# A change to a kernel

A Trainium2 kernel in raw Bass. Each change is traced through the code before it is run; then its result is given, and at the end why.

## The inputs

From the reference program:

~~~python
D_MODEL = 1024
BATCH = 1
SEQ = 256
DEPTH = 2
GRID_W = 64
CTX_LEN = 256
N_MIXERS = 3
N_MOD = 9
FFN_DIM = 2816
EPS = 1e-6
HYENA_ORDER = 2
HYENA_SHORT_K = 3
HYENA_EMB = 33
HYENA_BANDS = (HYENA_EMB - 1) // 2
HYENA_FILTER_HIDDEN = 64
HYENA_FAST_DECAY = 0.3
HYENA_SLOW_DECAY = 1.5
HYENA_DECAY_TARGET = 1e-2
SSM_INNER = 2 * D_MODEL
SSM_HEAD_DIM = 64
SSM_HEADS = SSM_INNER // SSM_HEAD_DIM
SSM_GROUPS = 8
HEADS_PER_GROUP = SSM_HEADS // SSM_GROUPS
SSM_STATE = 128
SSM_CONV_K = 3
SSM_CHUNK = 128
SSM_BC_DIM = SSM_GROUPS * SSM_STATE
SSM_CONV_DIM = SSM_INNER + 2 * SSM_BC_DIM
SSM_IN_DIM = SSM_INNER + SSM_CONV_DIM + 2 * SSM_HEADS
MLA_HEADS = 16
MLA_NOPE = 64
MLA_ROPE = 32
MLA_V = 64
MLA_Q_RANK = 768
MLA_KV_RANK = 256
MLA_QK = MLA_NOPE + MLA_ROPE
MLA_SCALE = MLA_QK ** -0.5
MLA_DOWN = MLA_Q_RANK + MLA_KV_RANK + MLA_ROPE
ROPE_AXIS = MLA_ROPE // 2
ROPE_BASE = 10000.0
Q_BLOCK = 128
N_HYENA = (DEPTH + N_MIXERS - 1) // N_MIXERS
N_MLA = DEPTH // N_MIXERS
~~~

The reference program's inputs, by name, type and shape:

~~~text
x: float32 [1, 256, 1024]
c: float32 [1, 1024]
ctx: float32 [1, 256, 1024]
c_ctx: float32 [1024]
ada_w: float32 [2, 1024, 9216]
ada_b: float32 [2, 9216]
ffn_in: float32 [2, 2, 1024, 5632]
ffn_out: float32 [2, 2, 2816, 1024]
hy_in_w: float32 [1, 1024, 3072]
hy_in_b: float32 [1, 3072]
hy_conv_w: float32 [1, 3, 3072]
hy_conv_b: float32 [1, 3072]
hy_pos_w1: float32 [1, 33, 64]
hy_pos_b1: float32 [1, 64]
hy_freq: float32 [1, 64]
hy_pos_w2: float32 [1, 64, 64]
hy_pos_b2: float32 [1, 64]
hy_pos_w3: float32 [1, 64, 4096]
hy_bias: float32 [1, 2, 1024]
hy_out_w: float32 [1, 1024, 1024]
hy_out_b: float32 [1, 1024]
mb_in_w: float32 [1, 1024, 6208]
mb_conv_w: float32 [1, 3, 4096]
mb_conv_b: float32 [1, 4096]
mb_dt_bias: float32 [1, 2, 32]
mb_A_log: float32 [1, 2, 32]
mb_D: float32 [1, 32]
mb_norm_w: float32 [1, 2048]
mb_out_w: float32 [1, 2048, 1024]
mla_w_down: float32 [0, 1024, 1056]
mla_q_norm: float32 [0, 768]
mla_w_uq: float32 [0, 768, 1536]
mla_kv_norm: float32 [0, 256]
mla_w_ukv: float32 [0, 256, 2048]
mla_w_o: float32 [0, 1024, 1024]
final_norm_w: float32 [1024]
~~~

## The kernel

This version passes the check below. Parts that the changes do not touch are left out, as marked.

~~~python
from contextlib import ExitStack, contextmanager
import concourse.bass as bass
from concourse import mybir
F32 = mybir.dt.float32
F32R = mybir.dt.float32r
ALU = mybir.AluOpType
ACT = mybir.ActivationFunctionType
AX = mybir.AxisListType
P = 128
D = 1024
DT = D // P
L = 256
NT = 2 * L
FFN = 2816
FT = FFN // P
INNER = 2048
IT = INNER // P
# ... lines 18 to 21 left out
CONVT = 32
MB_IN = 6208
EPS = 1e-6
CW = 2048
MODT = 9 * DT
# ... lines 27 to 45 left out
V_MB_CW = 272
V_MB_CB = 368
V_MB_NORM = 400
V_FINAL = 416
# ... lines 50 to 58 left out
        self.eng, self.sem, self.base, self.n = eng, sem, 0, 0
# ... lines 60 to 87 left out
        for name, add in (("w", w), ("q", q), ("h", h), ("gate", gate),
                          ("conv", conv), ("zf", zf), ("norm", norm)):
            plan[name] += add
def build(nc, t, out, kscr, afscr, cscr):
# ... lines 92 to 121 left out
    MBOUT = Place(plan, w=8, h=DT)
    plan_ffn("11")
    plan_norm("fin", 0)
    with ExitStack() as ctx:
        top = [16512]
        def at(name, shape, dt, offset):
            return nc.alloc_sbuf_tensor_at(name, shape, dt, offset=offset)
# ... lines 129 to 138 left out
        def sem(name):
            return ctx.enter_context(nc.semaphore(name))
        KB = 1024
        hT = sb("hT", [DT, NT])
        o_xh = room(16 * KB)
        o_xl = room(16 * KB)
        assert o_xl == o_xh + 16 * KB
        xhl = at("xhl", [P, 2, DT, NT], F32R, o_xh)
        xh, xl = xhl[:, 0], xhl[:, 1]
        xt = at("xt", [P, DT, NT], F32, o_xl)
# ... lines 149 to 156 stand in the diff
        dft = at("dft", [P, 1280], F32, big + 20 * KB)
        dfh = at("dfh", [P, 1280], F32R, big + 25 * KB)
        dfl = at("dfl", [P, 1280], F32R, big + 30 * KB)
        cst = at("cst", [2 * DT, P], F32, big + 35 * KB)
        scp = at("scp", [P, DT, 32], F32, big + 36 * KB)
        cT = at("cT", [P, 2 * DT], F32, big + 37 * KB)
        kev = at("kev", [P, 512], F32, big + 38 * KB)
        w3 = at("w3", [P, 2 * D], F32, big + 40 * KB)
        hpk = at("hpk", [P, HPK], F32, big + 48 * KB)
        decay = at("decay", [P, 2, D], F32, big + 56 * KB)
        feh = [at(f"feh{i}", [P, 2, 2, 512], F32R, o) for i, o in enumerate((o_xl, big + 64 * KB))]
        fel = [at(f"fel{i}", [P, 2, 2, 512], F32R, o) for i, o in enumerate((o_xl + 8 * KB, big + 72 * KB))]
        hsm = at("hsm", [P, 5, L], F32, big + 80 * KB)
        xb = at("xb", [P, 2, 24, L], F32, big)
# ... lines 171 to 178 stand in the diff
        mwh1 = at("mwh1", [P, CW], F32R, big + 32 * KB)
        o_raw = top[0]
        raw = [sb(f"raw{i}", [CW]) for i in range(2)]
        o_w = room(32 * KB)
        ada_k = raw + [at(f"ada_k{i}", [P, CW], F32, o) for i, o in enumerate(
            (o_w, o_w + 16 * KB, o_xh, o_xh + 8 * KB, o_w + 8 * KB, o_w + 24 * KB))]
        wh = [at(f"wh{i}", [P, CW], F32R, o_w + i * 8 * KB) for i in range(2)]
        wl = [at(f"wl{i}", [P, CW], F32R, o_w + (2 + i) * 8 * KB) for i in range(2)]
# ... lines 187 to 189 left out
        def core(name, cols, parts=P):
# ... lines 191 to 202 left out
        tt = [sb(f"tt{i}", [NT]) for i in range(4)]
# ... lines 204 to 206 left out
        pp = [sb(f"pp{i}", [NT]) for i in range(2)]
        csx = tt[0:2] + pp + [at(f"csx{i}", [P, 2 * L], F32, o_raw + (MBOUT.w + 1) % 2 * 8 * KB + 2 * i * KB)
                             for i in range(4)]
        tapv = pp + tt[2:4]
        ppn = pp + tt[0:2]
        inverse = at("inverse", [P, 4, P], F32, o_tt + 8 * KB)
        mirror = [at(f"mirror{i}", [P, 4, L], F32, big + (72 + 4 * i) * KB) for i in range(2)]
        odd = [at(f"odd{i}", [P, 4, P], F32, big + (80 + 2 * i) * KB) for i in range(2)]
# ... lines 215 to 227 left out
        mods = [sb(f"mods{i}", [MODT, 2]) for i in range(2)]
# ... lines 229 to 238 left out
        bank = [banks[i // 2][:, i % 2, :] for i in range(8)]
# ... lines 240 to 242 left out
        w_used = sem("w_used")
# ... lines 244 to 261 left out
        h_done = sem("h_done")
# ... lines 263 to 281 left out
        dve_own = sem("dve_own")
# ... lines 283 to 287 left out
        s_par = sem("s_par")
        s_set = sem("s_set")
        sc_done = sem("sc_done")
        hid_mm = sem("hid_mm")
        hid_arg = sem("hid_arg")
        hid_sin = sem("hid_sin")
# ... lines 294 to 299 stand in the diff
        spec_out = sem("spec_out")
        spec_st = [sem(f"spec_st{i}") for i in range(2)]
        spec_ld = sem("spec_ld")
        hy_ready = sem("hy_ready")
        hy_half = sem("hy_half")
        y_hi = sem("y_hi")
# ... lines 306 to 376 left out
        def _(sp):
# ... lines 378 to 395 left out
            def ada_stream(pl, order, src, cols, ada_pl, loads, pieces, every, bases):
                begin(pl)
                for j, chunk in enumerate(order):
# ... lines 399 to 403 left out
                    if j == 1:
                        if pl.w:
                            sp.wait_ge(w_used, pl.w)
# ... lines 407 to 431 left out
            for k in range(DT):
                if k == 2:
                    sp.dma_start(hT[:], rows(t["x_t"])).then_inc(s_x, 16)
# ... lines 435 to 461 left out
            sp.wait_ge(w_lo, MBOUT.w - 1)
# ... lines 463 to 465 left out
            sp.wait_ge(w_used, ZP.w + 8)
# ... lines 467 to 481 left out
            for j in range(1, DT):
                sp.wait_ge(w_lo, MBOUT.w - 1 + j)
# ... lines 484 to 498 left out
        def _(act):
            def split_hi(n, cols, r_slot, r_uses, w_free):
                act.wait_ge(raw_in[r_slot], r_uses * 16)
                if w_free is not None and w_free > 0:
                    act.wait_ge(w_used, w_free)
                return act.activation(wh[n % 2][:, 0:cols], raw[r_slot][:, 0:cols], ACT.Copy).then_inc(w_hi, 1)
# ... lines 505 to 508 left out
            def hi_tile(q, uses, dst, src=None):
                act.wait_ge(p_ready, uses)
                act.activation(dst, src if src is not None else pp[q % 2][:, :], ACT.Copy).then_inc(p_hi, 1)
            def root(key, n=NT):
# ... lines 513 to 515 left out
                act.activation(rs[:, 0:j], bank[7][:, 0:j], ACT.Sqrt, bias=eps[:, 0:1],
                               scale=1.0 / D).then_inc(rms_done, 1)
# ... lines 518 to 539 left out
            def ffn(key, layer, k0, ada, after, n=NT):
                pi, po = ffn_in[key], ffn_out[key]
# ... lines 542 to 547 left out
                def pair(i, last):
                    act.wait_ge(w_used, i * 2 + (pi.w + 1))
                    act.wait_ge(p_ready, i * 2 + pi.q)
                    if n == L:
                        for u in range(2):
                            act.activation(tt[2 + u][:, 0:n], bank[u][:, n:2 * n], ACT.Copy).then_inc(half_in, 1)
                        if last:
                            split_hi(po.w, OUT_COLS, po.raw % 2, po.raw // 2 + 1, po.w - 1)
                        else:
                            next_hi(pi, i, 0, 2, ahead=2)
                        for u in range(2):
                            act.wait_ge(half_sum, i * 2 + u + 1)
                            act.activation(tt[u][:, 0:n], tt[2 + u][:, 0:n], ACT.Silu).then_inc(gate_ready, 1)
                        act.wait_ge(w_used, i * 2 + (pi.w + 2))
                        for u in range(2):
                            act.activation(acc[:, u * n:u * n + n], bank[2 + u][:, n:2 * n], ACT.Copy).then_inc(half_in, 1)
                        if last:
                            next_hi(po, 0, 0, 4, OUT_COLS)
                        else:
                            next_hi(pi, i, 0, 2, ahead=3)
                    else:
                        for u in range(2):
                            act.activation(tt[u][:, 0:n], bank[u][:, 0:n], ACT.Silu).then_inc(gate_ready, 1)
                        if last:
                            split_hi(po.w, OUT_COLS, po.raw % 2, po.raw // 2 + 1, po.w - 1)
# ... lines 573 to 575 left out
                    for u in range(2):
                        hi_tile(pi.q + u, i * 2 + (pi.q + u + 1), gh[:, i * 2 + u, 0:n], pp[(pi.q + u) % 2][:, 0:n])
                for i in range(FT // 2):
                    pair(i, i == FT // 2 - 1)
                act.wait_ge(p_ready, pi.q + FT)
                if n == NT:
                    next_hi(po, 0, 0, 4, OUT_COLS)
                act.activation(rs[:, 8:9], eps[:], ACT.Sqrt)
                def mpair(i, last):
                    for um in range(2):
                        for half in range(2):
                            u = um * 2 + half
                            if not (last and um):
# ... lines 589 to 594 stand in the diff
                            act.activation(ost[:, m, :], hT[:, m, 0:L], ACT.Copy,
                                           scale=vecs[:, V_FINAL + m:V_FINAL + m + 1]).then_inc(fin_s, 1)
                        if key in FOLLOWS:
# ... lines 598 to 603 stand in the diff
                                         scale=mods[layer][:, DT * (k0 + 1) + k, g:g + 1])
                ins.then_inc(xs_done, 1)
            def square(pl, i, um, n):
                if n == NT and i * 2 + um == DT - 1:
                    act.wait_ge(h_lat, pl.h // DT)
                    act.wait_ge(acc_done, pl.h + DT - 2)
                    act.activation(tt[1][:, 0:L], hT[:, DT - 1, 0:L], ACT.Square).then_inc(sq_lat, 1)
                    act.wait_ge(h_done, pl.h + DT)
                    act.activation(tt[1][:, L:NT], hT[:, DT - 1, L:NT], ACT.Square).then_inc(sq_done, 1)
                    return
                act.wait_ge(h_done, i * 2 + (pl.h + um + 1))
                act.wait_ge(acc_done, i * 2 + (pl.h + um - 1))
                act.activation(tt[um][:, 0:n], hT[:, i * 2 + um, 0:n], ACT.Square).then_inc(sq_done, 1)
# ... lines 617 to 628 left out
            act.activation(rs[:, 17:18], eps[:], ACT.Copy).then_inc(z_free, 3)
            act.activation(rs[:, 18:19], eps[:], ACT.Copy).then_inc(cv_silu, 2)
            for layer in range(2):
                act.wait_ge(hid_arg, layer + 1)
                act.activation(hsm[:, 1 if layer == 0 else 4, :], hsm[:, 0, :], ACT.Sin).then_inc(hid_sin, 1)
            act.wait_ge(s_dft, 32)
            act.activation(dfh[:], dft[:], ACT.Copy).then_inc(dft_hi, 1)
            def squares(m0, m1):
                if m0 == 0:
                    act.wait_ge(s_x, 16)
                for m in range(m0, m1):
                    if m >= 2:
                        act.wait_ge(acc_done, m - 1)
                    act.activation(tt[m % 2][:], hT[:, m, :], ACT.Square).then_inc(sq_done, 1)
# ... lines 643 to 647 left out
            def spectra(unit, k0, k1):
                if unit > 1 and k0 == 0:
                    act.wait_ge(spec_st[unit % 2], 16)
                for kt in range(k0, k1):
                    x = unit * 5 + kt
                    act.wait_ge(spec_mm, x + 1)
                    act.activation(kst[unit % 2][:, kt, :], bank[4 + x % 2][:], ACT.Identity,
                                   scale=mask0 if kt == 2 else 1.0).then_inc(spec_out, 1)
# ... lines 656 to 691 left out
            def turned_hi(conv, j0, j1):
                for j in range(j0, j1):
                    act.wait_ge(vt_t, conv * 8 + j + 1)
                    act.activation(xh[:, TURN[j], :], bank[turn_bank(conv, j)][:], ACT.Copy).then_inc(vt_hi, 1)
            def hy_in_pair(i, last):
                for u in range(2):
# ... lines 698 to 704 left out
                    if last and u == 1:
# ... lines 706 to 708 left out
                        act.wait_ge(w_used, HYDFT.w - 1)
                        act.activation(wh[0][:, 0:1024], raw[0][:, 0:1024], ACT.Copy).then_inc(w_hi, 2)
                    elif i or u:
                        next_hi(HYIN, i, u, 2)
                    act.wait_ge(w_used, i * 2 + (HYIN.w + u + 1))
# ... lines 714 to 722 left out
            def odd_part(y):
# ... lines 724 to 726 left out
                act.activation(odd[y % 2][:].rearrange("p a n -> p (a n)"), bank[5][:], ACT.Copy).then_inc(odd_out, 1)
# ... lines 728 to 735 left out
            act.activation(wh[HYOUT.w % 2][:, 1024:CW], raw[HYOUT.raw % 2][:, 1024:CW], ACT.Copy).then_inc(out_hi, 1)
# ... lines 737 to 741 left out
            def y_high(k):
                act.wait_ge(inv_out, 7 if k < 4 else 8 + (k - 4) // 2)
                act.activation(xh[:, k, :], hyu[:, 8 + k, :], ACT.Copy).then_inc(y_hi, 1)
            for h in range(2):
                act.wait_ge(odd_mm, 8 + h)
                act.activation(odd[1][:, 2 * h:2 * h + 2, :].rearrange("p a n -> p (a n)"), bank[LAST_BACK[2 * h][0]][:, 0:L],
                               ACT.Copy).then_inc(odd_out, 1)
# ... lines 749 to 770 left out
            def conv_chunk(pl, j, split, dst, n, t0):
                u, first = j % 2, pl.conv - 3
                act.wait_ge(w_used, pl.w + j + 1)
                for s in range(2):
                    m = j * 2 + s
                    act.wait_ge(cv_silu, first + m + 1)
                    act.activation(tt[t0 + s][:, 0:n], bank[2 * u + s][:, 0:n], ACT.Identity,
                                   bias=vecs[:, V_MB_CB + first + m:V_MB_CB + first + m + 1],
                                   scale=vecs[:, V_MB_CW + CONVT + first + m:V_MB_CW + CONVT + first + m + 1]).then_inc(cv_in, 1)
                split()
                for s in range(2):
                    m = j * 2 + s
                    act.wait_ge(conv_free, pl.conv + m + 1)
                    act.activation(dst(m), tt[t0 + s][:, 0:n] if n == L else
                                   tt[t0 + s][:].rearrange("p (a n) -> p a n", a=2), ACT.Silu).then_inc(cv_silu, 1)
# ... lines 786 to 791 left out
            act.wait_ge(w_used, DTP.w + 1)
# ... lines 793 to 795 left out
            act.activation(tt[1][64:128, :], tt[0][64:128, :], ACT.Exp, scale=-1.0).then_inc(dt_e, 1)
# ... lines 797 to 800 left out
            for j in range(8):
                act.wait_ge(w_used, ZP.w + j + 1)
# ... lines 803 to 816 left out
            for b in range(4):
# ... lines 818 to 821 left out
                act.activation(btok[:, b // 2, (b % 2) * 512:(b % 2) * 512 + 512], bank[6 + b % 2][:],
                               ACT.Copy).then_inc(tb_out, 1)
            act.wait_ge(raw_in[MBOUT.raw % 2], 16 * (MBOUT.raw // 2 + 1))
            act.activation(mwh[:], raw[MBOUT.raw % 2][:], ACT.Copy).then_inc(w_hi, 1)
            def state_out(g):
                act.wait_ge(st_mm, g + 1)
                act.activation(ssb[:, :, g * 256:g * 256 + 256], bank[4 + g % 2][:].rearrange("p (a n) -> p a n", a=2),
                               ACT.Copy).then_inc(st_out, 1)
# ... lines 830 to 838 left out
            def d_x(g):
                act.wait_ge(tr_mm, 8 + 2 * (g // 2) + 2)
                for m in (2 * g, 2 * g + 1):
                    act.activation(xb[:, 0, m, :], xb[:, 0, m, :], ACT.Copy, scale=dcol[:, m:m + 1]).then_inc(dx_done, 1)
# ... lines 843 to 866 left out
            def group_roots(g0, g1):
                act.wait_ge(g_sum, g1)
                act.activation(rs[:, 2 * g0:2 * g1], group_sums(g0)[:, 2 * g0:2 * g1], ACT.Sqrt, bias=eps[:, 0:1],
                               scale=1.0 / L).then_inc(g_rms, 1)
            group_roots(0, GROUPS - 1)
            act.wait_ge(tr_mm, 8)
            act.wait_ge(raw_in[(MBOUT.raw + 1) % 2], 16 * ((MBOUT.raw + 1) // 2 + 1))
            act.activation(mwh1[:], raw[(MBOUT.raw + 1) % 2][:], ACT.Copy).then_inc(w_hi, 1)
            square_y(GROUPS)
            for g in range(GROUPS):
                act.wait_ge(p_ready, MBN.q + g + 1)
                act.activation(ynh[:, 2 * g:2 * g + 2, :].rearrange("p a n -> p (a n)"), ppn[g % 4][:],
                               ACT.Copy).then_inc(p_hi, 1)
                if g == 0:
                    group_roots(GROUPS - 1, GROUPS)
            act.wait_ge(head_mm, HEADS)
# ... lines 883 to 888 stand in the diff
                if j == 6:
                    chunk_hi(ffn_in["11"], 0)
            ffn("11", 1, 6, False, None, L)
            root("fin", L)
            out_v = out.rearrange("p (k n) -> p k n", k=DT)
            for c in (1, 3):
# ... lines 895 to 897 left out
        def _(dve):
            own = Chain(dve, dve_own)
            def split_lo(n_slot, count, cols, r_slot):
                dve.wait_ge(w_hi, count)
                dve.tensor_tensor(wl[n_slot][:, 0:cols], raw[r_slot][:, 0:cols],
                                  wh[n_slot][:, 0:cols].bitcast(F32), ALU.subtract).then_inc(w_lo, 1)
            def next_lo(pl, i, u, per, cols=CW):
                split_lo((pl.w + u + 1) % 2, i * per + (pl.w + u + 2), cols, (pl.raw + u + 1) % 2)
            def ada_weigh(n, pieces, c_ctx, bases, free=3):
                if bases:
                    dve.wait_ge(cb_in, 16 * bases)
                for i in range(2):
                    layer, m = ada_place(2 * n + i)
                    dve.wait_ge(ada_in[i], 16 * (n + 1))
                    half = 0.5 if m // DT in (2, 8) else 1.0
                    own(dve.scalar_tensor_tensor(banks[free][:].rearrange("p a n -> p (a n)"), pieces[i][:], half, cb0[:],
                                                 ALU.mult, ALU.mult, accum_out=mods[layer][:, m, 0:1]))
                    dve.scalar_tensor_tensor(pieces[i][:], pieces[i][:], half, c_ctx[:], ALU.mult, ALU.mult,
                                             accum_out=mods[layer][:, m, 1:2]).then_inc(ada_av, 1)
                layer, m = ada_place(2 * n)
                dve.wait_ge(ada_av, 2 * n + 2)
                x = mods[layer][:, m:m + 2, :]
                own(dve.tensor_tensor(x, x, vecs[:, V_ADA + MODT * layer + m:V_ADA + MODT * layer + m + 2].unsqueeze(2)
                                      .to_broadcast([P, 2, 2]), ALU.add))
# ... lines 922 to 930 left out
            def norm(key, layer, k0, w, n=NT):
# ... lines 932 to 944 left out
                def scaled(k):
                    if key in SCALED:
                        dve.wait_ge(xs_done, SCALED[key] * DT + k + 1)
                        if k == 0:
                            dve.tensor_tensor(xt[:, 0, 0:L], xs[:, 0, 0:L], bank[7][:, 0:L], ALU.mult).then_inc(xt_lat, 1)
                            dve.tensor_tensor(xt[:, 0, L:NT], xs[:, 0, L:NT], bank[7][:, L:NT], ALU.mult).then_inc(p_ready, 1)
# ... lines 951 to 953 left out
                    for g in range(n // L):
                        tok = slice(g * L, g * L + L)
                        ins = dve.scalar_tensor_tensor(xt[:, k, tok], hT[:, k, tok], m[:, DT * (k0 + 1) + k, g:g + 1],
# ... lines 957 to 960 left out
                def low(k, parts=range(n // L)):
# ... lines 962 to 965 left out
                    for g in parts:
                        tok = slice(g * L, g * L + L)
                        ins = dve.scalar_tensor_tensor(xl[:, k, tok], xt[:, k, tok], m[:, DT * k0 + k, g:g + 1],
                                                       xh[:, k, tok].bitcast(F32), ALU.add, ALU.subtract)
# ... lines 970 to 972 left out
                    low(0, (0,))
                    scaled(1)
                    low(0, (1,))
                for k in range(1 if halves else 0, DT):
                    if k + 1 < DT:
# ... lines 978 to 985 stand in the diff
                                                   mods[layer][:, i * 2 + (DT * k5 + um), w:w + 1], x,
                                                   ALU.mult, ALU.add)
                    if n == NT and i * 2 + um == DT - 1 and w == 0:
                        ins.then_inc(h_lat, 1)
                ins.then_inc(h_done, 1)
            def ffn(key, layer, k0, ada, after, n=NT):
                norm(key, layer, k0, ffn_in[key], n)
                pi, po = ffn_in[key], ffn_out[key]
                def gate_lo(i):
                    for u in range(2):
                        dve.wait_ge(p_hi, i * 2 + (pi.q + u + 1))
                        dve.tensor_tensor(gl[:, i * 2 + u, 0:n], pp[(pi.q + u) % 2][:, 0:n],
                                          gh[:, i * 2 + u, 0:n].bitcast(F32), ALU.subtract).then_inc(p_lo, 1)
                def pair(i, last):
                    if last:
                        split_lo((pi.w + 1) % 2, pi.w + FT, CW, (pi.raw + 1) % 2)
# ... lines 1002 to 1007 left out
                    if n == L:
                        dve.wait_ge(w_used, i * 2 + (pi.w + 1))
                        for u in range(2):
                            dve.wait_ge(half_in, i * 4 + u + 1)
                            dve.tensor_tensor(tt[2 + u][:, 0:n], tt[2 + u][:, 0:n], bank[u][:, 0:n], ALU.add).then_inc(half_sum, 1)
                    if last:
                        open_lo(po, OUT_COLS)
                    elif i:
                        next_lo(pi, i, 1, 2)
                    dve.wait_ge(w_used, i * 2 + (pi.w + 2))
                    if n == L:
                        for u in range(2):
                            dve.wait_ge(half_in, i * 4 + u + 3)
                            x = acc[:, u * n:u * n + n]
                            own.mark(dve.tensor_tensor(x, x, bank[2 + u][:, 0:n], ALU.add))
                        own.sync()
                    for u in range(2):
                        dve.wait_ge(gate_ready, i * 2 + (pi.gate + u + 1))
                        pp_free(i * 2 + (pi.q + u))
                        dve.tensor_tensor(pp[(pi.q + u) % 2][:, 0:n], tt[u][:, 0:n],
                                          acc[:, u * n:u * n + n] if n == L else bank[2 + u][:, 0:n],
                                          ALU.mult).then_inc(p_ready, 1)
                for i in range(FT // 2):
                    pair(i, i == FT // 2 - 1)
                if n == L:
                    next_lo(po, 0, 0, 4, OUT_COLS)
                gate_lo(FT // 2 - 1)
                def mpair(i, last):
                    for um in range(2):
                        for half in range(2):
                            u = um * 2 + half
                            if last and u == 3:
                                if after is not None:
                                    open_lo(after)
                            elif n == NT or i or u:
# ... lines 1043 to 1049 stand in the diff
                dve.wait_ge(k_used, DT)
                dve.tensor_copy(kev[:], bank[6][:]).then_inc(mods_in, 1)
                dve.wait_ge(k_turn, 1)
                dve.tensor_tensor(mods[0][:, 0:2 * DT, :].rearrange("p (g s) c -> p s g c", s=4),
                                  bank[7][:].rearrange("p (s g c) -> p s g c", s=4, g=4)[:, :, :, 0:2],
                                  vecs[:, V_ADA:V_ADA + 2 * DT].rearrange("p (g s) -> p s g", s=4).unsqueeze(3)
                                  .to_broadcast([P, 4, 4, 2]), ALU.add).then_inc(mods_out, 1)
# ... lines 1057 to 1064 left out
            dve.memset(rs[:, 21:22], 0.0).then_inc(h_done, DT)
# ... lines 1066 to 1068 left out
            def hidden(layer):
                arg, cyc, red = hsm[:, 2, :], hsm[:, 3, :], hsm[:, 0, :]
                dve.wait_ge(hid_mm, layer + 1)
                b = hpk[:, HPK - 3 + 2 * layer:HPK - 2 + 2 * layer]
                if layer:
                    dve.wait_ge(hid_sin, 1)
                own(dve.tensor_scalar(arg, bank[5][:, 0:L], b, hpk[:, HPK - 2:HPK - 1], ALU.add, ALU.mult))
                own(dve.tensor_scalar(cyc, arg, 0.15915494309189535, ROUND, ALU.mult, ALU.add))
                own(dve.tensor_scalar(cyc, cyc, ROUND, None, ALU.subtract))
                for part in TWO_PI:
                    own(dve.scalar_tensor_tensor(arg, cyc, -part, arg, ALU.mult, ALU.add))
# ... lines 1080 to 1142 left out
            def hy_in_pair(i, last):
                for u in range(2):
# ... lines 1145 to 1154 left out
                    for s in range(2):
# ... lines 1156 to 1164 left out
                        dve.scalar_tensor_tensor(dst[:, :, 0:L - 1], src[:, :, 1:L], tap(2), dst[:, :, 0:L - 1],
                                                 ALU.mult, ALU.add).then_inc(hy_ready, 1)
            dve.wait_ge(w_used, HYIN.w)
# ... lines 1168 to 1205 left out
            def y_low(k):
                dve.wait_ge(y_hi, k + 1)
                dve.tensor_tensor(xl[:, k, :], hyu[:, 8 + k, :], xh[:, k, :].bitcast(F32), ALU.subtract).then_inc(y_lo, 1)
# ... lines 1209 to 1230 left out
            for j in range(1, 5):
# ... lines 1232 to 1235 left out
                for um in range(2):
# ... lines 1237 to 1239 left out
                    else:
                        dve.wait_ge(w_used, HYOUT.w + j)
# ... lines 1242 to 1249 left out
                    ins.then_inc(h_done, 1)
# ... lines 1251 to 1253 left out
            def taps(pl, i, u, s, n, t0):
# ... lines 1255 to 1262 left out
                dve.scalar_tensor_tensor(dst[:, :, 0:L - 1], src[:, :, 1:L], tap(2), dst[:, :, 0:L - 1],
                                         ALU.mult, ALU.add).then_inc(conv_free, 1)
# ... lines 1265 to 1280 left out
            dve.wait_ge(w_used, DTP.w + 1)
# ... lines 1282 to 1357 left out
            def exponents(h):
# ... lines 1359 to 1364 left out
                dve.scalar_tensor_tensor(d_[:, P:2 * P], af[:, 0, P:L], tkd[:, 1, h:h + 1], af[:, 1, P:L],
                                         ALU.add, ALU.min).then_inc(d_done, 1)
# ... lines 1367 to 1386 left out
            for x in range(8):
                token_major(x)
                if x == 3:
                    dve.wait_ge(w_hi, MBOUT.w + 1)
                    dve.tensor_tensor(mwl[:], raw[MBOUT.raw % 2][:], mwh[:].bitcast(F32), ALU.subtract).then_inc(w_lo, 1)
# ... lines 1392 to 1427 left out
            def normed_low(g):
                dve.wait_ge(p_hi, MBN.q + g + 1)
                dve.tensor_tensor(ynl[:, 2 * g:2 * g + 2, :].rearrange("p a n -> p (a n)"), ppn[g % 4][:],
                                  ynh[:, 2 * g:2 * g + 2, :].rearrange("p a n -> p (a n)").bitcast(F32),
# ... lines 1432 to 1437 left out
                normed(g)
            dve.wait_ge(p_lo, MBN.q + GROUPS - 2)
            normed_low(GROUPS - 2)
            normed_low(GROUPS - 1)
            dve.wait_ge(w_hi, MBOUT.w + 2)
            dve.tensor_tensor(wl[(MBOUT.w + 1) % 2][:], raw[(MBOUT.raw + 1) % 2][:], mwh1[:].bitcast(F32),
# ... lines 1444 to 1450 stand in the diff
                if j == 6:
                    chunk_lo(ffn_in["11"], 0)
            ffn("11", 1, 6, False, None, L)
            invert_rms(norms["fin"], L)
            dve.wait_ge(rms_bc, norms["fin"].norm + 1)
# ... lines 1456 to 1461 left out
        def _(pool):
# ... lines 1463 to 1471 left out
            def add_square(pl, i, um, n):
                pool.wait_ge(sq_done, i * 2 + (pl.h + um + 1))
                pool.wait_ge(acc_done, i * 2 + (pl.h + um))
                pool.tensor_tensor(acc[:, 0:n], acc[:, 0:n], tt[um][:, 0:n], ALU.add).then_inc(acc_done, 1)
            def add_squares(pl, zeroed, n=NT):
                pool.wait_ge(acc_zero, zeroed)
                if pl.h == 0:
                    for i in range(DT // 2):
                        for um in range(2 if i < DT // 2 - 1 else 1):
# ... lines 1481 to 1483 left out
                            pool.tensor_tensor(acc[:, 0:n], acc[:, 0:n], tt[um][:, 0:n], ALU.add).then_inc(acc_done, 1)
# ... lines 1485 to 1488 left out
            def ffn(key, zeroed, n=NT):
                pi = ffn_in[key]
                pool.wait_ge(p_lo, pi.q + FT)
# ... lines 1492 to 1506 left out
            for x in range(8):
                if x > 1:
                    pool.wait_ge(inv_mm, x - 1)
                for o, n in enumerate(HALVES):
                    pool.wait_ge(cm_mul, x * 4 + o + 1)
                    pool.tensor_tensor(prod[x % 2][:, n, :], tt[2 * (o % 2)][:], tt[2 * (o % 2) + 1][:],
                                       ALU.subtract if n < 2 else ALU.add).then_inc(y_sum, 1)
            for k in range(1, 4):
                pool.wait_ge(y_hi, k + 1)
                pool.tensor_tensor(xl[:, k, :], hyu[:, 8 + k, :], xh[:, k, :].bitcast(F32), ALU.subtract).then_inc(y_lo_pool, 1)
# ... lines 1517 to 1529 left out
            for g in range(1, GROUPS - 2):
                pool.wait_ge(p_hi, MBN.q + g + 1)
                pool.tensor_tensor(ynl[:, 2 * g:2 * g + 2, :].rearrange("p a n -> p (a n)"), ppn[g % 4][:],
                                   ynh[:, 2 * g:2 * g + 2, :].rearrange("p a n -> p (a n)").bitcast(F32),
                                   ALU.subtract).then_inc(p_lo, 1)
            add_squares(MBOUT, 6, L)
            ffn("11", 7, n=L)
        @block.tensor
        def _(pe):
            def mm3(dst, wslot, lo, x_hi, x_lo, start, stop):
                h, l_ = wh[wslot][:, lo:lo + P], wl[wslot][:, lo:lo + P]
# ... lines 1541 to 1549 stand in the diff
                direct = key == "11"
                pe.wait_ge(acc_done, pl.h - (2 if direct else 1))
                for j in range(cols):
                    pe.matmul(bank[7][:, j:j + 1], acc[:, j * P:j * P + P], ones[:, 0:1], start=j == 0, stop=False)
                if direct:
                    pe.wait_ge(sq_done, pl.h - 1)
                    for j in range(cols):
                        ins = pe.matmul(bank[7][:, j:j + 1], tt[0][:, j * P:j * P + P], ones[:, 0:1], start=False, stop=False)
# ... lines 1558 to 1562 left out
                for j in range(cols):
                    if key in IN_HALVES and j == 2:
                        pe.wait_ge(sq_done, pl.h)
                    ins = pe.matmul(bank[7][:, j:j + 1], tt[1][:, j * P:j * P + P], ones[:, 0:1], start=False, stop=j == cols - 1)
# ... lines 1567 to 1569 left out
            def norm_spread(key, n=NT):
# ... lines 1571 to 1576 left out
            def keep_busy(key, w, count):
                unread = bank[4 if key == "01" else 2]
                for c in range(count):
                    pe.matmul(unread[:], wh[w.w % 2][:, c * P:c * P + P], wh[w.w % 2][:, 512:1024], start=True, stop=True)
            def norm(key, w=None, n=NT):
# ... lines 1582 to 1588 left out
            def first_pair(pl, q, n=NT, halves=0):
                def tiles(u, k):
# ... lines 1591 to 1596 left out
                    if k == DT - 1:
                        ins.then_inc(w_used, 1)
# ... lines 1599 to 1628 left out
            def two_tiles(wslot, banks, q, n=NT, halves=False, mixed=False):
                for k in range(DT):
# ... lines 1631 to 1636 left out
                    for s in range(2):
                        if halves:
                            ins = mm_pair(bank[banks + s], wslot, k * 256 + s * P, k)
                        else:
                            ins = mm3(bank[banks + s][:, 0:n], wslot, k * 256 + s * P, xh[:, k, 0:n], xl[:, k, 0:n],
                                      k == 0, k == DT - 1)
                ins.then_inc(w_used, 1)
            def ffn(key, n=NT):
                pi, po = ffn_in[key], ffn_out[key]
# ... lines 1646 to 1659 left out
                for i in range(FT // 2):
                    pair(i)
                def mpair(i, last):
                    for um in range(2):
                        pe.wait_ge(h_done, i * 2 + (po.h + um - 1))
                        for half in range(2):
                            u = um * 2 + half
                            n_ = po.w + u
                            pe.wait_ge(w_lo, i * 4 + (n_ + 1))
                            if u == 0:
                                pe.wait_ge(p_lo, pi.q + FT - 2)
                            for kk in range(11):
# ... lines 1672 to 1679 stand in the diff
            pe.wait_ge(s_fil, 16)
            def hidden(layer):
                if layer:
                    pe.wait_ge(hid_sin, 1)
                    pe.matmul(bank[5][:, 0:L], hpk[0:64, 384:512], hsm[0:64, 1, :], start=True, stop=True).then_inc(hid_mm, 1)
                else:
# ... lines 1686 to 1700 left out
            def spectra(unit, k0, k1):
                for kt in range(k0, k1):
# ... lines 1703 to 1706 left out
                    for k in range(2):
                        pe.wait_ge(p_lo, unit * 4 + 2 * k + eo + 1)
                        lo = k * 512 + kt * P if kt < 4 else 1024 + k * P
                        dst, x_hi, x_lo = bank[4 + x % 2][:], feh[unit % 2][:, eo, k, :], fel[unit % 2][:, eo, k, :]
                        pe.matmul(dst, dfh[:, lo:lo + P], x_hi, start=k == 0, stop=False)
                        pe.matmul(dst, dfh[:, lo:lo + P], x_lo, start=False, stop=False)
                        ins = pe.matmul(dst, dfl[:, lo:lo + P], x_hi, start=False, stop=k == 1)
# ... lines 1714 to 1771 left out
            def transform(conv, unit):
                x = conv * 4 + unit
                seg, half = unit // 2, unit % 2
# ... lines 1775 to 1818 left out
            pe.matmul(bank[0][:, 0:1], ones[:], ones[:, 0:1], start=True, stop=True).then_inc(w_used, 2)
            for j in range(4):
                pe.wait_ge(w_lo, HYOUT.w + j + 1)
                if j > 1:
                    pe.wait_ge(h_done, HYOUT.h + 2 * j - 2)
                if j < 3:
                    two_tiles((HYOUT.w + j) % 2, j % 2 * 2, 0, mixed=True)
                else:
                    for s in range(2):
# ... lines 1828 to 1830 left out
                        ins.then_inc(w_used if s else hy_half, 1)
# ... lines 1832 to 1850 left out
            ins.then_inc(w_used, 1)
# ... lines 1852 to 1984 left out
            def first_two(g):
                for k in (2 * g, 2 * g + 1):
                    h_, l_ = mwh[:, k * P:k * P + P], mwl[:, k * P:k * P + P]
                    pe.matmul(bank[4][:, 0:L], h_, ynh[:, k, :], start=k == 0, stop=False)
                    pe.matmul(bank[4][:, 0:L], h_, ynl[:, k, :], start=False, stop=False)
                    ins = pe.matmul(bank[4][:, 0:L], l_, ynh[:, k, :], start=False, stop=k == IT - 1)
                    h_ = mwh1[:, k * P:k * P + P]
                    pe.matmul(bank[5][:, 0:L], h_, ynh[:, k, :], start=k == 0, stop=False)
                    pe.matmul(bank[5][:, 0:L], h_, ynl[:, k, :], start=False, stop=False)
# ... lines 1994 to 1997 left out
            pe.wait_ge(w_lo, MBOUT.w + 1)
            pe.wait_ge(w_hi, MBOUT.w + 2)
            pe.wait_ge(h_done, MBOUT.h)
# ... lines 2001 to 2006 left out
            ins.then_inc(w_used, 1)
            pe.wait_ge(w_lo, MBOUT.w + 2)
            for k in range(IT):
                ins = pe.matmul(bank[5][:, 0:L], wl[(MBOUT.w + 1) % 2][:, k * P:k * P + P], ynh[:, k, :], start=False,
                                stop=k == IT - 1)
            ins.then_inc(w_used, 1)
            for j in range(2, DT):
# ... lines 2014 to 2020 stand in the diff
_INS = ['hy_pos_w3', 'hy_bias', 'mb_dt_bias', 'mb_A_log', 'mb_D']
def _constants():
    import math
    import numpy as np
    n = 2 * L
# ... lines 2026 to 2106 left out
~~~

## The check

Each version is built for the chip and then run in the instruction-level simulator with its race detector on. The run must end, and the outputs must be finite and agree with the reference within bounds. A version can fail by a data race, a semaphore race, a deadlock, NaN or inf, wrong values, a read of memory that it has not written, or a refusal by the build. The simulator fills memory that was never written with NaN and refuses most reads of bytes that still belong to an earlier tile.

## Change 1, to the kernel above

~~~diff
--- before.py
+++ after.py
@@ -149,8 +149,8 @@
         xs = at("xs", [P, DT, NT], F32, o_xh)
         xtok = at("xtok", [P, 2, 2, INNER], F32, o_xh)
         big = room(88 * KB)
-        gh = at("gh", [P, FT, NT], F32R, big)
-        gl = at("gl", [P, FT, NT], F32R, big + 44 * KB)
+        ghl = at("ghl", [P, 2, FT, NT], F32R, big)
+        gh, gl = ghl[:, 0], ghl[:, 1]
         ksb = at("ksb", [P, 4, 5, 512], F32, big)
         hyu = at("hyu", [P, 24, NT], F32, big + 40 * KB)
         kst = [at(f"kst{i}", [P, 5, 512], F32, big + 10 * i * KB) for i in range(2)]
@@ -171,8 +171,8 @@
         csb = at("csb", [P, 8, L], F32, big + 48 * KB)
         zsb = at("zsb", [P, IT, L], F32, big + 56 * KB)
         ssb = at("ssb", [P, 2, INNER], F32, big + 72 * KB)
-        ynh = at("ynh", [P, IT, L], F32R, big)
-        ynl = at("ynl", [P, IT, L], F32R, big + 56 * KB)
+        ynhl = at("ynhl", [P, 72, L], F32R, big)
+        ynh, ynl = ynhl[:, 0:IT, :], ynhl[:, 56:56 + IT, :]
         ost = at("ost", [P, DT, L], F32, o_xh)
         mwh = at("mwh", [P, CW], F32R, big + 40 * KB)
         mwl = at("mwl", [P, CW], F32R, big + 24 * KB)
@@ -294,6 +294,7 @@
         hid_odd = sem("hid_odd")
         xs_done = sem("xs_done")
         half_sum = sem("half_sum")
+        out_half = sem("out_half")
         half_in = sem("half_in")
         fil_mm = sem("fil_mm")
         spec_mm = sem("spec_mm")
@@ -589,6 +590,8 @@
                                 next_hi(po, i, u, 4, OUT_COLS, ahead=2)
                             elif half == 0 and after is not None:
                                 split_hi(after.w, CW, after.raw % 2, after.raw // 2 + 1, after.w - 1)
+                        if n == L and not (last and um):
+                            low_half(1, k0 + 2, i * 2 + um, i * 4 + (po.w + 2 * um + 2))
                         square(po, i, um, n)
                         if key == "11":
                             m = i * 2 + um
@@ -598,6 +601,10 @@
                             scaled_ahead(i * 2 + um, *FOLLOWS[key][1:])
                 for i in range(DT // 2):
                     mpair(i, i == DT // 2 - 1)
+            def low_half(layer, k5, m, chunk_done):
+                act.wait_ge(w_used, chunk_done)
+                act.activation(tt[2 + m % 2][:, 0:L], bank[4 + m % 2][:, L:2 * L], ACT.Copy,
+                               scale=mods[layer][:, DT * k5 + m, 0:1]).then_inc(out_half, 1)
             def scaled_ahead(k, layer, k0):
                 for g in range(2):
                     ins = act.activation(xs[:, k, g * L:g * L + L], hT[:, k, g * L:g * L + L], ACT.Copy,
@@ -883,6 +890,8 @@
             r = MBOUT.raw + 2
             split_hi(MBOUT.w + 2, CW, r % 2, r // 2 + 1, None)
             for j in range(DT):
+                if 1 < j < DT - 1:
+                    low_half(1, 5, j, MBOUT.w + j + 1)
                 if 1 <= j < 6:
                     chunk_hi(MBOUT, j + 2)
                 square(MBOUT, j // 2, j % 2, L)
@@ -978,8 +987,15 @@
                         scaled(k + 1)
                     low(k)
                 second_lo()
-            def residual(pl, layer, k5, i, um, n, chunk_done):
+            def residual(pl, layer, k5, i, um, n, chunk_done, half=0):
                 dve.wait_ge(w_used, chunk_done)
+                if half:
+                    x = hT[:, i * 2 + um, 0:L]
+                    own(dve.scalar_tensor_tensor(x, bank[4 + um][:, 0:L], mods[layer][:, i * 2 + (DT * k5 + um), 0:1], x,
+                                                 ALU.mult, ALU.add))
+                    dve.wait_ge(out_half, half)
+                    dve.tensor_tensor(x, x, tt[2 + um][:, 0:L], ALU.add).then_inc(h_done, 1)
+                    return
                 for w in range(n // L):
                     x = hT[:, i * 2 + um, w * L:w * L + L]
                     ins = dve.scalar_tensor_tensor(x, bank[4 + um][:, w * L:w * L + L],
@@ -1043,7 +1059,8 @@
                                 next_lo(po, i, u, 4, OUT_COLS)
                             if ada and half == 0:
                                 ada_weigh(ada_out_ffn[key].load + 2 * i + um, ada_rawo, cb1o, 0 if i or um else C_BASES[key] + 1, 1)
-                        residual(po, layer, k0 + 2, i, um, n, i * 4 + (po.w + 2 * um + 2))
+                        residual(po, layer, k0 + 2, i, um, n, i * 4 + (po.w + 2 * um + 2),
+                                 5 + i * 2 + um + 1 if n == L and not (last and um) else 0)
                 for i in range(DT // 2):
                     mpair(i, i == DT // 2 - 1)
             def take_mods():
@@ -1444,7 +1461,7 @@
                               ALU.subtract).then_inc(w_lo, 1)
             chunk_lo(MBOUT, 2)
             for j in range(DT):
-                residual(MBOUT, 1, 5, j // 2, j % 2, L, MBOUT.w + j + 1)
+                residual(MBOUT, 1, 5, j // 2, j % 2, L, MBOUT.w + j + 1, j - 1 if 1 < j < DT - 1 else 0)
                 if 1 <= j < 6:
                     dve.wait_ge(w_used, MBOUT.w + j + 1)
                     chunk_lo(MBOUT, j + 2)
@@ -1541,9 +1558,11 @@
                 pe.matmul(dst, h, x_hi, start=start, stop=False)
                 pe.matmul(dst, h, x_lo, start=False, stop=False)
                 return pe.matmul(dst, l_, x_hi, start=False, stop=stop)
+            def mm_half(b, wslot, lo, x_hi_lo, x_hi, start, stop):
+                pe.matmul(b[:, 0:2 * L], wh[wslot][:, lo:lo + P], x_hi_lo, start=start, stop=False)
+                return pe.matmul(b[:, 0:L], wl[wslot][:, lo:lo + P], x_hi, start=False, stop=stop)
             def mm_pair(b, wslot, lo, k):
-                pe.matmul(b[:, 0:2 * L], wh[wslot][:, lo:lo + P], xhl[:, :, k, 0:L], start=k == 0, stop=False)
-                return pe.matmul(b[:, 0:L], wl[wslot][:, lo:lo + P], xh[:, k, 0:L], start=False, stop=k == DT - 1)
+                return mm_half(b, wslot, lo, xhl[:, :, k, 0:L], xh[:, k, 0:L], k == 0, k == DT - 1)
             def norm_sums(key, n=NT):
                 pl = norms[key]
                 cols = n // P
@@ -1672,8 +1691,12 @@
                                 k = half * 11 + kk
                                 if k == FT - 2 and um == 0:
                                     pe.wait_ge(p_lo, pi.q + FT)
-                                ins = mm3(bank[4 + um][:, 0:n], n_ % 2, kk * P, gh[:, k, 0:n], gl[:, k, 0:n],
-                                          k == 0, k == FT - 1)
+                                if n == L and not (last and um):
+                                    ins = mm_half(bank[4 + um], n_ % 2, kk * P, ghl[:, :, k, 0:L], gh[:, k, 0:L],
+                                                  k == 0, k == FT - 1)
+                                else:
+                                    ins = mm3(bank[4 + um][:, 0:n], n_ % 2, kk * P, gh[:, k, 0:n], gl[:, k, 0:n],
+                                              k == 0, k == FT - 1)
                             ins.then_inc(w_used, 1)
                 for i in range(DT // 2):
                     mpair(i, i == DT // 2 - 1)
@@ -2014,7 +2037,12 @@
                 pe.wait_ge(w_lo, MBOUT.w + j + 1)
                 pe.wait_ge(h_done, MBOUT.h + j - 1)
                 for k in range(IT):
-                    ins = mm3(bank[4 + j % 2][:, 0:L], (MBOUT.w + j) % 2, k * P, ynh[:, k, :], ynl[:, k, :], k == 0, k == IT - 1)
+                    if j < DT - 1:
+                        ins = mm_half(bank[4 + j % 2], (MBOUT.w + j) % 2, k * P, ynhl[:, k:k + 57:56, :], ynh[:, k, :],
+                                      k == 0, k == IT - 1)
+                    else:
+                        ins = mm3(bank[4 + j % 2][:, 0:L], (MBOUT.w + j) % 2, k * P, ynh[:, k, :], ynl[:, k, :],
+                                  k == 0, k == IT - 1)
                 ins.then_inc(w_used, 1)
             ffn("11", n=L)
             norm("fin", n=L)
~~~

### Trace

1. The hunks in order.
- `gh`, `gl` become views of one tensor `ghl` [P, 2, FT, NT] at `big`.
- `ynh`, `ynl` become rows 0:16 and 56:72 of `ynhl` [P, 72, L] at `big`.
- A semaphore `out_half` is added.
- ACT `ffn.mpair` calls `low_half` for n == L, except on the last tile.
- ACT `low_half` waits on `w_used`, reads `bank[4 + m % 2][:, L:2L]`, writes `tt[2 + m % 2][:, 0:L]` and increments `out_half`.
- The ACT MBOUT loop calls `low_half` for j = 2..6.
- DVE `residual` gains a `half` branch: it reads `bank[4 + um][:, 0:L]`, waits on `out_half`, adds `tt[2 + um]` and increments `h_done`.
- DVE `ffn` passes half = 6 + m; DVE MBOUT passes j − 1.
- PE gains `mm_half`, and `mm_pair` is rewritten on it.
- PE FFN output and MBOUT j = 2..6 use `mm_half` into banks 4 and 5.

2. Layout. `gh` holds 22 × 512 × 4 = 45056 bytes = 44 KiB, so `ghl[:, 1]` starts at `big + 44 KB`, where `gl` was. A row of `ynhl` is 256 × 4 = 1 KiB, so row 56 is `big + 56 KB`, the old `ynl`. Its 72 KiB lie inside `room(88 * KB)`. `ynhl` now spans `mwl` (24 KiB), `mwh1` (32), `mwh` (40) and `csb` (48), but only rows 0:16 and 56:72 are addressed. `ynhl[:, k:k + 57:56, :]` selects rows k and k + 56; for k = 15 these are 15 and 71, with stop 72, in range. The writers are `ynh[:, 2 * g:2 * g + 2, :]` on ACT and `ynl[...]` on DVE and Pool, which now write under the name `ynhl`. `hi_tile` and `gate_lo` write `gh[:, i * 2 + u, 0:n]` and `gl[...]` under `ghl`, columns 0:L, which are the columns that `ghl[:, :, k, 0:L]` reads.

3. Operand legality. The middle step of `ghl[:, :, k, 0:L]` is 22 × 512 = 11264 elements, and that of the `ynhl` slice is 56 × 256 = 14336. The Trainium skill, SBUF — State Buffer, says a step of 32768 elements overflows the 16-bit field; both steps are below it and stay inside the tensor's row. The matmul output `b[:, 0:2 * L]` is 512 fp32, one bank. ACT reads PSUM and writes fp32 to SBUF with a [P, 1] scale. Both new DVE ops take at most one PSUM tensor input. All are legal.

4. Values. At k = 0 the first matmul has `start=True` and writes all 512 columns: hi·hi in 0:L and hi·lo in L:2L. The second, with `start=False`, adds lo·hi onto 0:L, whose bits are set. DVE forms x + mod × bank[0:L] and then adds `tt`, which ACT scaled. In FFN, DVE's index is `i * 2 + (DT * k5 + um)` with k5 = k0 + 2 = 8, and ACT's is `DT * k5 + m` with `k0 + 2` = 8; both give 64 + m, column 0, layer 1. In MBOUT both give 40 + j. The three products of `mm3` are all present.

5. Counting `out_half`. MBOUT increments at j = 2, 3, 4, 5, 6, reaching 1..5, and DVE waits for j − 1 = 1..5. FFN "11", the only printed call with n = L, increments at m = 0..6, reaching 6..12, and DVE waits for `5 + i * 2 + um + 1` = 6..12. At m = 7 both sides skip and PE uses `mm3`. One engine increments, in order, so each wait names one instruction.

6. Can ACT and DVE block each other? At j = 2 ACT waits for `w_used >= MBOUT.w + 3`. PE's j = 2 needs `w_lo >= MBOUT.w + 3`, given by `chunk_lo(MBOUT, 2)` before the DVE loop, and `h_done >= MBOUT.h + 1`, given by residual 0. At j = 4 PE needs `chunk_lo(MBOUT, 4)`, issued at DVE trip 2, which needs `chunk_hi(MBOUT, 4)` from ACT trip 2, placed after `low_half` of j = 2 and ahead of that of j = 4. At j = 6 the pattern repeats with trip 4. `square` of j waits on `h_done` of j, and `low_half` of j stands before it on ACT, so residual j is released. The bodies of `chunk_hi` and `chunk_lo` are left out. In FFN the `next_hi(..., ahead=2)` calls before `low_half` wait at most for this tile's `w_used` if `next_hi` follows `split_hi`; its body is not printed. No cycle appears in the printed lines.

7. Reuse of the banks and of `tt[2:4]`. PE restarts bank `4 + j % 2` at trip j after `pe.wait_ge(h_done, MBOUT.h + j - 1)`. That count is the final add of residual j − 2, which follows `own(...)` and the `out_half` wait, so both readers have finished. ACT rewrites `tt[2 + j % 2]` at trip j after `w_used` of j, and PE's trip j waited for residual j − 2, the last reader of that tile. In FFN "11" the pair stage uses `tt[2 + u]`; its Silu reader is on ACT and leads through `gate_ready`, `p_ready`, `p_lo` to PE's wait `p_lo >= pi.q + FT`, ahead of the `w_used` that `low_half` awaits. `ppn` uses only `pp` and `tt[0:2]`. These reuses are ordered.

8. The two readers of one bank. At MBOUT j = 2:
- ACT: `act.wait_ge(w_used, chunk_done)` with MBOUT.w + 3, then the read of `bank[4][:, 256:512]`.
- DVE: `dve.wait_ge(w_used, chunk_done)` with the same MBOUT.w + 3, then the read of `bank[4][:, 0:256]`.

Does anything order these two reads? `dve.wait_ge(out_half, half)` stands after the `scalar_tensor_tensor` that reads the bank, so it guards only the add. ACT's copy waits on nothing from DVE for this trip: its earlier `square` of j = 1 waited for `h_done` of residual 1 only. Both instructions cover all 128 partitions and are released by one increment. The Trainium skill, PSUM — Partial Sum Buffer, states that two engines on the same bank and quadrant at once collide, reads against reads included and at disjoint columns too, with wrong data possible. No printed line closes this. The same holds for j = 3 (bank 5) through j = 6, and for FFN m = 0..6.

9. Comparison with the existing halves in the pair stage. There ACT copies `bank[u][:, n:2 * n]` and increments `half_in`, and DVE runs `dve.wait_ge(half_in, i * 4 + u + 1)` before it reads `bank[u][:, 0:n]`. That code serializes the two engines on the bank; the new branch puts the corresponding wait after the bank read, which confirms step 8 as a new pattern.

10. Weighing. Layout, values, counts and buffer reuse close, and no deadlock shows. The one open fault is the unordered ACT and DVE access to one PSUM bank, missing an edge on every schedule and first met at MBOUT j = 2 on bank 4. How the detector treats two reads of disjoint columns the Trainium skill does not say; if it let them through, the simulated values would agree. The forecast is a failure by a data race.

Verdict before the run: it fails with a data race (chance of passing: 30 in 100).

### Result

The version failed with a data race.

~~~text
PsumBankConflict: PSUM bank conflict (core 0): Activation READ(banks2) and the earlier DVE READ(banks2) both use PSUM bank 4, partitions 0-31, and nothing orders them: the earlier instruction is DVE instruction #1376 and engine Activation is only synchronized with DVE instructions through #1374.
Prior Instruction I-6072 : DVE TensorScalarPtr wait:S[w_used]>=160 out=[dt.float32@hT_49_set+1024:[[4096, 128], [1, 256]]] in=[dt.float32@banks2_set:[[1024, 128], [1, 256]], dt.float32@mods1_149_set+84:[[144, 128], [1, 1]], dt.float32@hT_49_set+1024:[[4096, 128], [1, 256]]] op0=AluOpType.mult reverse0=False op1=AluOpType.add reverse1=False apply_transpose=False is_tensor_scalar_addr=False is_scalar_tensor_tensor=True is_tensor_tensor_scan=False negate_second_output=False  update:S[dve_own]++1
Current Instruction I-2814 : ACT Activation wait:S[w_used]>=160 out=[dt.float32@tt2_115_set:[[512, 128], [1, 256]]] in=[dt.float32@banks2_set+256:[[1024, 128], [1, 256]], 0, dt.float32@mods1_149_set+84:[[144, 128], [1, 1]], 0] func=ActivationFunctionType.Copy  update:S[out_half]++1
~~~

## Trying a fix

Step 8 found this: Activation's copy and DVE instruction #1376 are both released by `w_used` 160, and both read bank 4 at j = 2. `dve.wait_ge(out_half, half)` must precede the bank read; inside `residual` this mends both MBOUT and FFN, as in step 9's pattern.

~~~diff
--- before.py
+++ after.py
@@ -992,7 +992,7 @@
                 if half:
                     x = hT[:, i * 2 + um, 0:L]
+                    dve.wait_ge(out_half, half)
                     own(dve.scalar_tensor_tensor(x, bank[4 + um][:, 0:L], mods[layer][:, i * 2 + (DT * k5 + um), 0:1], x,
                                                  ALU.mult, ALU.add))
-                    dve.wait_ge(out_half, half)
                     dve.tensor_tensor(x, x, tt[2 + um][:, 0:L], ALU.add).then_inc(h_done, 1)
                     return
~~~

DVE now reads the bank only after Activation's copy has completed, for MBOUT j = 2 to 6 and FFN m = 0 to 6. The counts stay 1 to 12, and the moved wait adds no cycle, since `low_half` needs nothing from the same residual. The remaining risk is a fault that the first one hid, likely in left-out users of `tt[2:4]` or in the strided reads. A pass is the likelier outcome. Chance of passing: 87 in 100.

The patched version passed the check.

The run confirms that the moved wait orders the two bank reads on every `half` trip, in MBOUT and in FFN "11", and that no fault hidden behind it shows in the simulator (the patched version was not run on a chip). The patch cures the fault. It gives up the overlap of ACT's copy with DVE's bank read in one tile and keeps the rest of the change.

## Why change 1 failed

The rule that decides the case comes from the Trainium skill, PSUM — Partial Sum Buffer: two engines on one bank and quadrant must be ordered, even for two reads of disjoint columns. Before the change, `residual` was the only reader of the bank on these trips, so DVE's plain read needed no order against ACT. On a chip the fault does harm when the reads overlap: that page reports a collision error and wrong data for colliding readers.

The trace in hindsight. Step 8 decided it and holds, and step 9 pointed to the repair. The doubt of step 10 is settled: the detector refuses two engines' unordered reads of disjoint columns in one bank and quadrant. Step 6 rested on the left-out bodies of `chunk_hi`, `chunk_lo` and `next_hi`; the patched version keeps those lines, and its run ended without a deadlock. Its pass also agrees with the layout, values and counts of steps 2, 4 and 5. Step 7 says too much for MBOUT j = 2 and 3: residuals 0 and 1 are called with `half` 0, so they make no `out_half` wait and do not read `tt[2 + um]`. Within the loop the bank has only DVE as a reader on those two earlier trips, so PE's `h_done` wait still guards it; the earlier users of `tt[2:4]` stand partly in left-out lines. The trace named no second fault; the later trips of step 8 are the same one, and the failing run stopped before them.

To carry over. When a change lets a second engine access a PSUM bank, check that a wait, direct or through other engines, holds one engine's access to the bank until the other's has completed; a wait that guards only the use of the copied data does not do this. Disjoint columns and read-only access do not excuse two engines on one bank and quadrant.
